# A change to a kernel

A Trainium2 kernel in Tile for eight cores. Each change is traced through the code before it is run; then its result is given, and at the end why.

## The inputs

From the reference program:

~~~python
D_MODEL = 2048
BATCH = 1
SEQ = 512
DEPTH = 1
D_MIX = D_MODEL
NSA_HEADS = 16
NSA_KV_GROUPS = 4
NSA_REP = NSA_HEADS // NSA_KV_GROUPS
HEAD_DIM = 64
NSA_WIDTH = NSA_HEADS * HEAD_DIM
GMLP_WIDTH = D_MIX - NSA_WIDTH
GMLP_GROUPS = 8
GMLP_GROUP_DIM = GMLP_WIDTH // GMLP_GROUPS
GMLP_CHUNK = 128
CMP_BLOCK = 32
CMP_STRIDE = 16
CMP_HIDDEN = 256
SEL_BLOCK = 64
SEL_TOPK = 16
WINDOW = 512
Q_BLOCK = 128
N_BRANCH = 3
Q_COLS = NSA_WIDTH
KV_COLS = NSA_KV_GROUPS * HEAD_DIM
GATE_COLS = NSA_HEADS * N_BRANCH
IN_COLS = Q_COLS + 6 * KV_COLS + GATE_COLS + 2 * GMLP_WIDTH
D_FF = 5632
CONV_WIDTH = 3
NORM_EPS = 1e-6
LN_EPS = 1e-5
NEG_BIG = -1e30
SEL_BIG = 1e9
kernel_name = "hybrid_nsa_gmlp_convffn"
_drawn_inputs = setup_float32
def setup_float32(seed: int = 0) -> dict:
    key = jax.random.key(0)
    ks = jax.random.split(key, 18)
    f32 = jnp.float32
    nrm = lambda k, shape, s: jax.random.normal(k, shape, f32) * s
    return {
        "x": nrm(ks[0], (BATCH, SEQ, D_MODEL), 1.0),
        "attn_norm_w": 1.0 + nrm(ks[1], (D_MODEL,), 0.02),
        "w_in": nrm(ks[2], (D_MODEL, IN_COLS), D_MODEL ** -0.5),
        "q_norm_w": 1.0 + nrm(ks[3], (HEAD_DIM,), 0.02),
        "k_norm_w": 1.0 + nrm(ks[4], (N_BRANCH, HEAD_DIM), 0.02),
        "cmp_pos": nrm(ks[5], (2, CMP_BLOCK, HEAD_DIM), 0.1),
        "cmp_w1": nrm(ks[6], (2, CMP_BLOCK * HEAD_DIM, CMP_HIDDEN), (CMP_BLOCK * HEAD_DIM) ** -0.5),
        "cmp_w2": nrm(ks[7], (2, CMP_HIDDEN, HEAD_DIM), CMP_HIDDEN ** -0.5),
        "gmlp_ln_w": 1.0 + nrm(ks[8], (GMLP_WIDTH,), 0.02),
        "gmlp_ln_b": nrm(ks[9], (GMLP_WIDTH,), 0.02),
        "spatial_w": nrm(ks[10], (GMLP_GROUPS, GMLP_CHUNK, GMLP_CHUNK), 0.5 * GMLP_CHUNK ** -0.5),
        "spatial_b": 1.0 + nrm(ks[11], (GMLP_GROUPS, GMLP_CHUNK), 0.1),
        "w_out": nrm(ks[12], (D_MIX, D_MODEL), D_MIX ** -0.5),
        "ffn_norm_w": 1.0 + nrm(ks[13], (D_MODEL,), 0.02),
        "w_up": nrm(ks[14], (D_MODEL, 2 * D_FF), D_MODEL ** -0.5),
        "conv_w": nrm(ks[15], (CONV_WIDTH, 2 * D_FF), CONV_WIDTH ** -0.5),
        "conv_b": nrm(ks[16], (2 * D_FF,), 0.02),
        "w_down": nrm(ks[17], (D_FF, D_MODEL), D_FF ** -0.5),
    }
def setup_float32(seed=0):
    import zlib
    import numpy as np
    out = dict(_drawn_inputs(seed))
    spreads = {}
    factors = {'attn_norm_w': 4.316,
     'q_norm_w': 8.0,
     'k_norm_w': 8.0,
     'gmlp_ln_w': 8.0,
     'gmlp_ln_b': 8.0,
     'ffn_norm_w': 4.065,
     'conv_b': 4.262}
    for name, (base, spread) in spreads.items():
        noise = np.random.default_rng([zlib.crc32(name.encode()), seed]).standard_normal(out[name].shape)
        drawn = base * np.exp(spread * noise) if base else spread * noise
        out[name] = jnp.asarray(drawn.astype(out[name].dtype))
    for name, factor in factors.items():
        out[name] = (out[name] * factor).astype(out[name].dtype)
    return out
def setup_inputs():
    return {k: jnp.asarray(v).astype(jnp.bfloat16) for k, v in setup_float32(0).items()}
~~~

## The kernel

This version passes the check below. Parts that the changes do not touch are left out, as marked.

~~~python
import numpy as np
import concourse.bass as bass
from concourse import mybir
AF = mybir.ActivationFunctionType
ALU = mybir.AluOpType
AX = mybir.AxisListType
BF = mybir.dt.bfloat16
F16 = mybir.dt.float16
F32 = mybir.dt.float32
EIGHT = ("core_a", "core_b", "hbm")
NEG = -1e30
C_G = (2.0 / np.pi) ** 0.5
def input_shard_spec():
    return {
        "w_out": (None, EIGHT),
        "w_down": (None, EIGHT),
        "spatial_w": (EIGHT, None, None),
        "spatial_b": (EIGHT, None),
        "gmlp_ln_w": (EIGHT,),
        "gmlp_ln_b": (EIGHT,),
        "ffn_norm_w": (EIGHT,),
    }
def _consts():
# ... lines 24 to 26 left out
    ident = np.eye(128, dtype=np.float32)
    mask_t = np.where(p[:, None] <= p[None, :], 0.0, NEG)
    tri = np.zeros((128, 512))
    tri[:, 384:] = np.where(p[None, :] <= p[:, None], 0.0, NEG)
    n = np.arange(32)
    t = np.arange(512)
    ok = (16 * n[None, :] + 31 <= t[:, None]) & (n[None, :] < 31)
    tc_ = np.where(ok, 0.0, NEG).reshape(4, 128, 32).transpose(1, 0, 2).reshape(128, 128)
    mct = np.full((128, 512), NEG)
# ... lines 36 to 49 left out
    s2 = (sl - s1.astype(np.float32)).astype(np.float16)
    qrows = np.repeat(np.stack([s1, s2], 1)[:, :, None], 512, axis=2)
    qrows = qrows.reshape(32, 512).astype(np.float16)
    par = np.stack([np.full((2, 128), v) for v in ([[0], [1]], [[1], [0]])]).astype(bf)
    pair = (p[:, None] % 64 == p[None, :] % 64).astype(np.float32)
    qrows = qrows.reshape(8, 2, 2, 512).transpose(0, 2, 1, 3).reshape(16, 1024)
    return pair, par, cb, ident.astype(np.float16), ident, krows, qrows
def kernel(tc, ins, outs):
    nc = tc.nc
    V, S, G, PE, SP = nc.vector, nc.scalar, nc.gpsimd, nc.tensor, nc.sync
# ... lines 60 to 65 left out
    ):
        def T(pool, shape, dt, name, **kw):
            return pool.tile(shape, dt, name=name, **kw)
        def PA(shape, dt=F32, tag="A"):
            ctr[0] += 1
            tot = 512 if dt == F32 else 1024
            t = ps.tile([128, tot], dt, name=f"ps{ctr[0]}", tag=tag)
            v = t[:, : int(np.prod(shape[1:]))]
            if len(shape) == 3:
                v = v.rearrange("p (a b) -> p a b", a=shape[1])
            if len(shape) == 4:
                v = v.rearrange("p (a b c) -> p a b c", a=shape[1], b=shape[2])
            return v
        def W(shape, dt, name, bufs=2, pool=None):
            ctr[0] += 1
            return (pool or wk).tile(shape, dt, name=f"{name}_{ctr[0]}", tag=name, bufs=bufs)
        mix = T(per, [128, 8, 4, 256], BF, "mix")
        mixA = [mix[:, :, 0], mix[:, :, 1]]
        mixB = [mix[:, :, 2], mix[:, :, 3]]
        x1g = [T(per, [128, 8, 2, 256], BF, f"x1g{h}") for h in range(2)]
        lng = T(per, [128, 8, 8], F32, "lng")
        ssg = [T(per, [128, 8, 2], F32, f"ssg{h}") for h in range(2)]
        ag0t = T(per, [128, 8, 3, 256], BF, "ag0")
        ag1t = [T(per, [128, 8, 2, 256], BF, f"ag1{h}") for h in range(2)]
        ag2t = T(per, [64, 8, 256], BF, "ag2")
        ag0f = ag0t[:].rearrange("p r t c -> p (r t c)").bitcast(F16)
        kvg = [ag0f[:, h * 2048 : h * 2048 + 2048].rearrange("p (r c) -> p r c", r=8) for h in range(2)]
        ag1f = ag1t[0][:].rearrange("p r t c -> p (r t c)").bitcast(F16)
        ccg = ag1f[0:64, 0:768].rearrange("p (r c) -> p r c", r=8)
        ag0 = [ag0t[:], mix[:, :, 0:3]]
        ag1 = [t[:] for t in ag1t]
        ag2 = [ag2t[:], mix[0:64, :, 3]]
        shared = [mix] + x1g + [lng] + ssg + [ag0t] + ag1t + [ag2t]
        cc_cm = tc.collective(
            replica_groups=[list(range(8))], shared_outs=[t[:] for t in shared], sems=24
        )
        cc = cc_cm.__enter__()
        sem = iter(cc.sems)
        def bcast(dst, src, pat):
            s = next(sem)
            inc = cc.remote_dma_broadcast_einops(dst, src, remote_sem=s, repeat=pat)
            return lambda: cc.wait_inc(s, inc, acquire=[dst])
        ET = mybir.EngineType
        ms = tc.manual_schedule(engines={ET.PE, ET.Activation, ET.DVE, ET.Pool, ET.SP})
        ms.__enter__()
        wo = T(per, [128, 16, 256], BF, "wo")
        wu1 = T(per, [128, 16, 768], BF, "wu1")
# ... lines 113 to 118 left out
        vr2 = T(per, [128, 128], BF, "vr2")
        vc1 = T(per, [128, 64], F32, "vc1")
        vc2 = T(per, [128, 64], F32, "vc2")
        identb, mask_t = cb[:, 0:128], cb[:, 128:256]
# ... lines 123 to 137 left out
        QA = T(wk, [128, 2, 512], F16, "QA")
        QB = T(wk, [128, 2, 512], F16, "QB")
        KS = T(wk, [128, 512], F16, "KS")
        KW = T(wk, [128, 512], F16, "KW")
        KC = T(wk, [128, 128], F16, "KC")
        xs = T(per, [128, 4, 256], BF, "xs")
        early_cm = tc.sbuf_pool(name="early", bufs=1)
        early = early_cm.__enter__()
# ... lines 146 to 148 left out
        sb_bc = T(early, [128, 128], BF, "sb_bc")
        wi = T(early, [128, 16, 582], BF, "wi")
        w1 = T(early, [128, 16, 256], BF, "w1")
        xTs = [
            x1g[i][:].rearrange("p r t c -> p (r t c)").bitcast(F16).rearrange("p (t k) -> p t k", k=8) for i in range(2)
        ]
        xo = T(early, [128, 1024], BF, "xo")
        xoT = [T(early, [128, 64, 8], F16, f"xoT{i}") for i in range(2)]
        pair = T(early, [128, 128], F32, "pair")
        wz = T(early, [128, 256], BF, "wz")
        def ld(dst, src):
            SP.dma_start(out=dst, in_=src)
        def wi_load(lo, off, n):
            ld(wi[:, :, lo : lo + n], win[:, :, bass.ds(off, n)])
        half_neg = T(per, [128, 8], F32, "half_neg")
        V.memset(wz[:], 0.0)
        V.memset(half_neg[:], -0.5)
        for i in range(2):
            ld(xo[64 * i : 64 * i + 64, :], x[0, bass.ds(pid * 64, 64), 1024 * i : 1024 * i + 1024])
        S.dma_start(out=id16[:], in_=d_i16[:, :])
        S.dma_start(out=vr1[0:16, :], in_=ins["attn_norm_w"].rearrange("(r c) -> r c", c=128))
        S.dma_start(out=pair[:], in_=d_pair[:, :])
        S.dma_start(out=vr1[35:36, :], in_=ins["gmlp_ln_w"].rearrange("(o d) -> o d", o=1))
        wact = T(per, [128, 1], BF, "wact")
        S.activation(wact[:], wz[:, 0:1], AF.Square)
        V.memset(QA[64:128], 0.0)
        V.memset(QB[0:64], 0.0)
        V.memset(KC[0:64, :], 0.0)
        V.memset(ones32[:], 1.0)
        V.memset(onesb[:], 1.0)
        gpid = G.partition_id()
        gpar = gpid % 2
        G.dma_start(
            out=vr1[16:32, :], in_=ins["cmp_pos"].rearrange("i (c l) d -> (i c) (l d)", l=2)[bass.ds(gpar * 16, 16), :]
        )
        for i in range(2):
            cs = slice(64 * i, 64 * i + 64)
# ... lines 186 to 193 left out
        def gate(ap):
            ld(scr[0:1, ntok[0] : ntok[0] + 1], ap if ap.dtype == BF else ap.bitcast(BF)[:, 0:1])
            ntok[0] += 1
        scr = T(per, [128, 64], BF, "scr")
        ntok = [0]
        last = []
        def bulk(dst, src):
            if len(last) >= 2:
                prev = last.pop(0)
                ld(scr[0:1, ntok[0] : ntok[0] + 1], prev)
                ntok[0] += 1
            ld(dst, src)
            d2 = dst[0:1]
            while len(d2.shape) > 2:
                d2 = d2[:, 0]
            last.append(d2[:, 0:1])
        def loads2():
            wi_load(192, pid * 128, 128)
            wi_load(320, pid * 6 + 2560, 6)
            ld(KS[64:128, :], d_kr[:, 0:512])
            ld(KW[0:64, :], d_kr[:, 512:1024])
            for k in range(0, 16, 8):
                ld(w1[:, k : k + 8], ins["cmp_w1"].rearrange("i (c p) n -> p i c n", p=128)[:, bass.ds(par, 1), k : k + 8])
            ld(w2[:], ins["cmp_w2"].rearrange("i (c p) n -> p i c n", p=128)[:, bass.ds(par, 1)])
            ld(KC[64:128, :], d_kr[:, 1024:1152])
            ld(cb[:], d_b[:, :])
            ld(QA[67:69], d_qr[bass.ds(pid * 2, 2), :].rearrange("s (a c) -> s a c", a=2))
            ld(QB[3:5], d_qr[bass.ds(pid * 2, 2), :].rearrange("s (a c) -> s a c", a=2))
        def loads2b():
            for k in range(0, 16, 8):
                ld(wi[:, k : k + 8, 326:454], win[:, k : k + 8, bass.ds(pid * 128 + 3632, 128)])
            ld(spw[:], ins["spatial_w"][0])
            ld(lnb_bc[:], ins["gmlp_ln_b"][:].partition_broadcast(128))
            ld(sb_bc[:], ins["spatial_b"].rearrange("o d -> (o d)").partition_broadcast(128))
            for k in range(0, 16, 8):
                ld(wi[:, k : k + 8, 454:582], win[:, k : k + 8, bass.ds(pid * 128 + 2608, 128)])
        wor = ins["w_out"].rearrange("(k p) n -> p k n", p=128)
        wup = ins["w_up"].rearrange("(k p) n -> p k n", p=128)
        def loads3():
            for q in (2, 3, 0, 1):
                bulk(wo[:, q * 4 : q * 4 + 4], wor[:, q * 4 : q * 4 + 4])
            ld(xs[:], x[0].rearrange("(b p) n -> p b n", p=128)[:, :, bass.ds(pid * 256, 256)])
            for q in range(4):
                for half in range(2):
                    bulk(
                        wu1[:, q * 4 : q * 4 + 4, half * 384 : half * 384 + 384],
                        wup[:, q * 4 : q * 4 + 4, bass.ds(pid * 704 + 5632 * half, 384)],
                    )
            late_small()
        def late_small():
            for half in range(2):
                o = pid * 704 + 5632 * half
                for w in range(3):
                    a = ins["conv_w"][w][bass.ds(o, 640)].rearrange("(r c) -> r c", c=128)
                    ld(vr2[w * 10 + half * 5 : w * 10 + half * 5 + 5, :], a)
                cs = slice(64 * half, 64 * half + 64)
                ld(vr2[30:33, cs], ins["conv_w"][:, bass.ds(o + 640, 64)])
                ld(vr2[33 + half * 5 : 38 + half * 5, :], ins["conv_b"][bass.ds(o, 640)].rearrange("(r c) -> r c", c=128))
                ld(vr2[43:44, cs], ins["conv_b"][bass.ds(o + 640, 64)].rearrange("(o c) -> o c", o=1))
            ld(id32[:], d_i32[:, :])
        def rsqrt(dst, ss, eps):
            n = ss.shape[-1]
            m_ = W([128, 8], F32, "rs", 4)
            V.tensor_scalar(m_[:, 0:n], ss, eps, None, ALU.add)
            G.tensor_tensor(dst, m_[:, 0:n], half_neg[:, 0:n], ALU.pow)
        CX = T(early, [128, 512], F16, "CX")
        VT = T(wk, [128, 4, 2, 65], F16, "VT")
        V.memset(VT[:], 1.0)
        VC = T(wk, [128, 65], F16, "VC")
        V.memset(VC[:], 0.0)
        V.memset(VC[0:32, 64:65], 1.0)
        uT = T(wk, [128, 512], F16, "uT")
# ... lines 266 to 284 left out
        def warm(n):
            p_ = PA([128, 512], tag="A")
            for _ in range(n):
                PE.matmul(p_[:, 0:256], wz[:, 0:128], wz[:], start=True, stop=True)
# ... lines 289 to 335 left out
        def blk_x(b, k):
            return xTs[k // 8][:, b * 128 : b * 128 + 128, k % 8]
        def proj_x(b, lo, hi):
            if lo == 0:
                pxs[b] = PA([128, 192])
            for k in range(lo, hi):
                PE.matmul(pxs[b], blk_x(b, k), wi[:, k, 0:192], start=k == 0, stop=k == 15)
        def proj_q(h):
            p_ = PA([128, 2, 134], tag="B")
            pqs[h] = p_
            for i in range(2):
                for k in range(16):
                    PE.matmul(p_[:, i], blk_x(2 * h + i, k), wi[:, k, 192:326], start=k == 0, stop=k == 15)
        def diags(r):
            out_ = []
            for i in range(4):
                t = W([128, 128], F16, "qkd", 8, early)
                V.tensor_scalar(t[:], id16[:], r[:, i : i + 1], None, ALU.mult)
                out_.append(t)
            return out_
        def stats(srcs):
            sq = W([128, 2, 128], BF, "qksq", 2, early)
            if len(srcs) == 1:
                S.activation(sq[:], srcs[0], AF.Square)
            else:
                for i, s_ in enumerate(srcs):
                    S.activation(sq[:, i], s_, AF.Square)
            ss_ = W([128, 4], F32, "qkss")
            V.tensor_reduce(ss_[:], sq[:].rearrange("p b (a d) -> p (b a) d", d=64), AX.X, ALU.add)
            r = W([128, 4], F32, "qkr")
            rsqrt(r[:], ss_[:], 64e-6)
            return r
        st_ = {}
        def cx1(h):
            r = stats([pxs[2 * h + i][:, 0:128] for i in range(2)])
            tx = W([128, 2, 128], F16, "tokx", 2, early)
            tcx = W([128, 2, 128], F16, "tokc", 2, early)
            for i in range(2):
                p_ = pxs[2 * h + i]
                S.copy(tx[:, i], p_[:, 0:128])
                V.tensor_copy(
                    tcx[:, i].rearrange("p (o d) -> p o d", o=2), p_[:, 128:192].unsqueeze(1).broadcast_to((128, 2, 64))
                )
            st_["x", h] = (r, tx, tcx)
        def cx2(h):
            r, tx, tcx = st_["x", h]
            d = diags(r)
            pk = PA([128, 4, 128], tag="B")
            for x_ in range(2):
                for i in range(2):
                    PE.matmul(pk[:, 2 * x_ + i], tx[:, i], d[2 * i + x_][:], start=True, stop=True)
            pc = PA([128, 2, 128], tag="B")
            for i in range(2):
                PE.matmul(pc[:, i], tcx[:, i], id16[:], start=True, stop=True)
            st_["x2", h] = (pk, pc)
        def cx3(h):
            pk, pc = st_["x2", h]
            hs = slice(h * 256, h * 256 + 256)
            S.copy(CX[:, hs], pc.rearrange("p b t -> p (b t)"))
            kp = W([128, 2, 128], F32, "kp", 2, early)
            for x_ in range(2):
                rows = slice(64 * x_, 64 * x_ + 64)
                V.tensor_scalar(kp[rows], pk[rows, 2 * x_ : 2 * x_ + 2], kcol[rows, 0:1], None, ALU.mult)
            for i in range(2):
                V.scalar_tensor_tensor(
                    pay[:, 2 * h + i], pxs[2 * h + i][:, 0:128], vc1[:, 36:37], kp[:, i], ALU.mult, ALU.add
                )
        def cq1(h):
            p_ = pqs[h]
            r = stats([p_[:, :, 0:128]])
            S.copy(tokq[h][:, :, 64:192], p_[:, :, 0:128])
            S.activation(gat[:, 2 * h : 2 * h + 2], p_[:, :, 128:134], AF.Tanh, scale=0.5)
            st_["q", h] = r
        def cq2(h):
            d = diags(st_["q", h])
            tq = tokq[h]
            pa = PA([128, 2, 2, 128], tag="B")
            pb = PA([128, 2, 2, 128], tag="B")
            for a in range(2):
                for i in range(2):
                    PE.matmul(pa[:, a, i], tq[:, i, 64 + 64 * a : 192 + 64 * a], d[2 * i + a][:], start=True, stop=True)
            for a in range(2):
                for i in range(2):
                    PE.matmul(pb[:, a, i], tq[:, i, 64 * a : 128 + 64 * a], d[2 * i + a][:], start=True, stop=True)
            hs = slice(h * 256, h * 256 + 256)
            S.activation(QA[0:64, :, hs], pa[0:64].rearrange("p a i t -> p a (i t)"), AF.Copy, scale=qw8_t[0:64, 0:1])
            V.tensor_scalar(
                QB[64:128, :, hs], pb[64:128].rearrange("p a i t -> p a (i t)"), qw8_t[64:128, 0:1], None, ALU.mult
            )
        def kv_in(h):
            hs = slice(h * 256, h * 256 + 256)
            S.copy(KS[0:64, hs], kvg[h][0:64, bass.ds(vslot, 1), :].rearrange("p o c -> p (o c)"))
            S.copy(KW[64:128, hs], kvg[h][64:128, bass.ds(vslot, 1), :].rearrange("p o c -> p (o c)"))
            S.copy(
                VT[:, 2 * h : 2 * h + 2, :, 0:64],
                kvg[h][:, bass.ds(vslot + 1, 1), :].rearrange("p o (b a d) -> p (o b) a d", b=2, a=2),
            )
        def gates():
            g = gat[:].rearrange("p b c -> p (b c)")
            G.tensor_scalar(g, g, 0.5, 0.5, ALU.mult, ALU.add)
        def proj_v(b):
            p_ = PA([128, 128])
            for k in range(16):
                PE.matmul(p_, blk_x(b, k), wi[:, k, 326:454], start=k == 0, stop=k == 15)
            S.activation(vg[:, b], p_, AF.Gelu_apprx_tanh, accum_out=lns[:, b, 0:1])
            j_ = W([128, 128], BF, "vsq", 2, early)
            S.activation(j_[:], vg[:, b], AF.Square, accum_out=lns[:, b, 1:2])
        ups_ = {}
        def proj_u():
            p_ = PA([128, 512])
            for k in range(16):
                PE.matmul(p_, wi[:, k, 454:582], xTs[k // 8][:, :, k % 8], start=k == 0, stop=k == 15)
            ups_["u"] = p_
        def post_u():
            p_ = ups_["u"]
            t = W([128, 512], F32, "gel", 1, early)
            S.activation(t[:], p_, AF.Square)
            V.tensor_scalar(t[:], t[:], C_G * 0.044715, C_G, ALU.mult, ALU.add)
            V.tensor_tensor(t[:], t[:], p_, ALU.mult)
            S.activation(t[:], t[:], AF.Tanh)
            V.scalar_tensor_tensor(uT[:], t[:], 1.0, p_, ALU.add, ALU.mult)
        def compress0():
            nn = 31
            blk = W([128, 16, 32], F16, "blk", 1, early)
            st_["blk"] = blk
            for half in range(2):
                rows = slice(64 * half, 64 * half + 64)
                ap = CX[rows, :].rearrange("p (n c l) -> p n c l", c=8, l=2)
                for ch in range(2):
                    G.tensor_tensor(
                        blk[rows, ch * 8 : ch * 8 + 8, 0:nn],
                        ap[:, ch : ch + nn, :, half].rearrange("p n c -> p c n"),
                        vc1[rows, 16 + 8 * ch : 24 + 8 * ch].unsqueeze(2).broadcast_to((64, 8, nn)),
                        ALU.add,
                    )
        def compress():
            nn = 31
            blk = st_["blk"]
            ph = PA([128, 2, 32], tag="B")
            st_["ph"] = ph
            for ct in range(2):
                for c in range(16):
                    PE.matmul(
                        ph[:, ct, 0:nn], w1[:, c, ct * 128 : ct * 128 + 128], blk[:, c, 0:nn],
                        start=c == 0, stop=c == 15,
                    )
        def compress1():
            S.activation(hidT[:, :, 0:31], st_["ph"][:, :, 0:31], AF.Gelu_apprx_tanh)
        def compress2():
            pk = PA([128, 64], tag="B")
            for ct in range(2):
                PE.matmul(pk, hidT[:, ct, :], w2[:, ct], start=ct == 0, stop=ct == 1)
            V.tensor_copy(kct[:, 0:64], pk)
            V.tensor_copy(kcx[0:32, 32:96], pk[0:32, :])
            j_ = W([128, 64], F32, "kcj", 1, early)
            ss = W([128, 1], F32, "kcss")
            S.activation(j_[:], pk, AF.Square, accum_out=ss[:])
            r = W([128, 1], F32, "kcr")
            rsqrt(r[:], ss[:], 64e-6)
            st_["c"] = r
        def compress3():
            r = st_["c"]
            d = W([128, 128], F16, "qkd", 8, early)
            V.tensor_scalar(d[:], id16[:], r[:, 0:1], None, ALU.mult)
            pt = PA([128, 128], tag="B")
            PE.matmul(pt, kct[:], d[:], start=True, stop=True)
            V.tensor_scalar(kcx[0:64, 0:32], pt[0:64, 0:32], vc1[0:64, 34:35], 8.0, ALU.mult, ALU.mult)
        def cc_in():
            S.copy(KC[0:64, 0:32], ccg[:, bass.ds(vslot, 1), 0:32].rearrange("p o c -> p (o c)"))
            S.copy(VC[0:32, 0:64], ccg[0:32, bass.ds(vslot + 1, 1), 32:96].rearrange("p o c -> p (o c)"))
        oT = [T(wk, [128, 256], BF, f"oT{h}") for h in range(2)]
        KQ = ((KS, QA), (KW, QB))
        def att_s(h, heads=(0, 1)):
            for a in heads:
                for i in range(2):
                    b = 2 * h + i
                    bs = slice(b * 128, b * 128 + 128)
                    nk = (b + 1) * 128
                    for br, (K, Q) in enumerate(KQ):
                        p_ = PA([128, 512], tag="B")
                        PE.matmul(p_[:, 0:nk], Q[:, a, bs], K[:, 0:nk], start=True, stop=True)
                        j_ = W([128, 512], BF, "sj", 3, early)
                        V.tensor_tensor_reduce(
                            out=j_[:, 0:nk], in0=p_[:, 0:nk], in1=trim[:, 512 - nk : 512], op0=ALU.add, op1=ALU.max,
                            scale=1.0, scalar=-3e38, accum_out=mx[h][:, a, i, br : br + 1],
                        )
        def att_sc(h):
            p_ = PA([128, 4, 32], tag="B")
            for a in range(2):
                for i in range(2):
                    b = 2 * h + i
                    bs = slice(b * 128, b * 128 + 128)
                    PE.matmul(p_[:, 2 * a + i], QA[:, a, bs], KC[:, 0:32], start=True, stop=True)
            t = W([128, 4, 32], F32, "scm", 2, early)
            tm = tcm[:, h * 64 : h * 64 + 64]
            for a in range(2):
                V.tensor_tensor(
                    t[:, 2 * a : 2 * a + 2].rearrange("p i n -> p (i n)"),
                    p_[:, 2 * a : 2 * a + 2].rearrange("p i n -> p (i n)"), tm, ALU.add,
                )
            V.tensor_reduce(mx[h][:, :, :, 2].rearrange("p a i -> p (a i)"), t[:], AX.X, ALU.max)
        def att_t(h):
            hs = slice(h * 256, h * 256 + 256)
            V.tensor_scalar(mt[h][:, :, :, 64:67], mx[h][:], -60000.0, -1.0, ALU.max, ALU.mult)
            V.tensor_scalar(mt[h][:, :, :, 0:3], mx[h][:], -60000.0, -1.0, ALU.max, ALU.mult)
            pm = PA([128, 4, 128], F16, tag="B")
            for a in range(2):
                for i in range(2):
                    PE.transpose(pm[:, 2 * a + i], mt[h][:, a, i], id16[:])
            S.copy(QA[64:67, :, hs], pm[64:67].rearrange("p (a i) q -> p a (i q)", a=2))
            V.tensor_copy(QB[0:3, :, hs], pm[0:3].rearrange("p (a i) q -> p a (i q)", a=2))
        PT = {}
        def att_e(h):
            blocks = (2 * h, 2 * h + 1)
            hs = slice(h * 256, h * 256 + 256)
            for a in range(2):
                for br, (K, Q) in enumerate(KQ):
                    pt = W([128, 4, 256], F16, "PT", 4)
                    PT[h, a, br] = pt
                    for j0 in range(0, 2 * h + 2, 2):
                        p_ = PA([128, 2, 256], tag="B")
                        for j in (j0, j0 + 1):
                            ks_ = K[:, j * 128 : j * 128 + 128]
                            o_ = p_[:, j - j0]
                            if j < blocks[0]:
                                PE.matmul(o_, ks_, Q[:, a, hs], start=True, stop=True)
                            elif j == blocks[0]:
                                PE.matmul(o_, ks_, Q[:, a, hs], start=True, stop=False)
                                PE.matmul(o_[:, 0:128], identb, mask_t, start=False, stop=True)
                            else:
                                bs = slice(blocks[1] * 128, blocks[1] * 128 + 128)
                                PE.matmul(o_[:, 0:128], ks_, Q[:, a, bs], start=True, stop=False)
                                PE.matmul(o_[:, 0:128], identb, mask_t, start=False, stop=True)
                        n = 512 if j0 < blocks[0] else 384
                        S.activation(
                            pt[:, j0 : j0 + 2].rearrange("p a b -> p (a b)")[:, 0:n],
                            p_.rearrange("p a b -> p (a b)")[:, 0:n], AF.Exp,
                        )
            p_ = PA([128, 2, 256], tag="B")
            for a in range(2):
                PE.matmul(p_[:, a], KC[:], QA[:, a, hs], start=True, stop=False)
                PE.matmul(p_[:, a], identb, mct[:, hs], start=False, stop=True)
            pt = W([128, 2, 256], F16, "PTc", 1)
            S.activation(pt[:], p_, AF.Exp)
            PT[h, 2] = pt
        def att_o(h):
            pos = []
            for i in range(2):
                b = 2 * h + i
                po = PA([128, 6, 65], tag="B")
                pos.append(po)
                for a in range(2):
                    for br in range(2):
                        for j in range(b + 1):
                            if j < 2 * h + 1:
                                l = PT[h, a, br][:, j, i * 128 : i * 128 + 128]
                            else:
                                l = PT[h, a, br][:, j, 0:128]
                            PE.matmul(po[:, 3 * a + 1 + br], l, VT[:, j, br], start=j == 0, stop=j == b)
                for a in range(2):
                    PE.matmul(po[:, 3 * a], PT[h, 2][:, a, i * 128 : i * 128 + 128], VC[:], start=True, stop=True)
            cfs = [W([128, 6], F32, "cf") for _ in range(2)]
            o1s = [W([128, 6, 64], F16, "o1", 2) for _ in range(2)]
            o2s = [W([128, 2, 64], F16, "o2") for _ in range(2)]
            for i in range(2):
                V.tensor_scalar(cfs[i][:], pos[i][:, :, 64], 1e-30, None, ALU.max)
            for i in range(2):
                V.reciprocal(cfs[i][:], cfs[i][:])
            for i in range(2):
                V.tensor_tensor(cfs[i][:], cfs[i][:], gat[:, 2 * h + i], ALU.mult)
            for i in range(2):
                V.tensor_tensor(
                    o1s[i][:], pos[i][:, :, 0:64], cfs[i][:].unsqueeze(2).broadcast_to((128, 6, 64)), ALU.mult
                )
            for i in range(2):
                ov = o1s[i][:].rearrange("p (a r) d -> p a r d", a=2)
                V.tensor_tensor(o2s[i][:], ov[:, :, 0], ov[:, :, 1], ALU.add)
            for i in range(2):
                ov = o1s[i][:].rearrange("p (a r) d -> p a r d", a=2)
                V.tensor_tensor(o2s[i][:], o2s[i][:], ov[:, :, 2], ALU.add)
            pT = PA([128, 2, 128], F16, tag="B")
            for i in range(2):
                PE.transpose(pT[:, i], o2s[i][:].rearrange("p a d -> p (a d)"), id16[:])
            S.copy(oT[h][:], pT.rearrange("p i t -> p (i t)"))
        wT = T(wk, [128, 128], F16, "wT")
        GC = T(wk, [128, 128], F32, "GC")
        def gmlp_setup():
            sm = W([128, 128], F16, "spm", 1, early)
            G.affine_select(sm[:], spw[:], pattern=[[-1, 128]], base=0, channel_multiplier=1, compare_op=ALU.is_ge, fill=0.0)
            p_ = PA([128, 128], F16, tag="B")
            PE.transpose(p_, sm[:], id16[:])
            V.tensor_copy(wT[:], p_)
            p2 = PA([128, 128], tag="B")
            PE.matmul(p2, lnb_bc[:], wT[:], start=True, stop=True)
            V.tensor_tensor(GC[:], p2, sb_bc[:], ALU.add)
            V.tensor_scalar(GC[:], GC[:], 0.5, None, ALU.mult)
        bT = [T(wk, [128, 256], BF, f"bT{h}") for h in range(2)]
        lnm = {}
        def gmlp_stats():
            st = W([128, 8], F32, "lst")
            V.tensor_reduce(st[:], lng[:].rearrange("p r c -> p c r"), AX.X, ALU.add)
            s3 = st[:].rearrange("p (b s) -> p b s", s=2)
            mu = T(wk, [128, 4], F32, "mu")
            V.tensor_scalar(mu[:], s3[:, :, 0], 1.0 / 1024, None, ALU.mult)
            mu2 = W([128, 4], F32, "mu2")
            V.tensor_tensor(mu2[:], mu[:], mu[:], ALU.mult)
            var = W([128, 4], F32, "var")
            V.scalar_tensor_tensor(var[:], s3[:, :, 1], 1.0 / 1024, mu2[:], ALU.mult, ALU.subtract)
            r = T(wk, [128, 4], F32, "lr")
            rsqrt(r[:], var[:], 1e-5)
            lnm["mu"], lnm["r"] = mu, r
        def gmlp():
            mu, r = lnm["mu"], lnm["r"]
            p_ = PA([128, 4, 128], tag="B")
            for b in range(4):
                vh = W([128, 128], F16, "vh")
                V.tensor_scalar(vh[:], vg[:, b], mu[:, b : b + 1], r[:, b : b + 1], ALU.subtract, ALU.mult)
                PE.matmul(p_[:, b], vh[:], wT[:], start=True, stop=True)
            t = W([128, 4, 128], F16, "gt", 1)
            V.scalar_tensor_tensor(
                t[:], p_, lnw_h[:, 0:1], GC[:].unsqueeze(1).broadcast_to((128, 4, 128)), ALU.mult, ALU.add
            )
            for h in range(2):
                V.tensor_tensor(
                    bT[h][:], t[:, 2 * h : 2 * h + 2].rearrange("p a b -> p (a b)"), uT[:, 256 * h : 256 * h + 256], ALU.mult
                )
        x1r = [T(per, [128, 2, 256], BF, f"x1r{h}") for h in range(2)]
        x1w = [T(wk, [128, 2, 256], BF, f"x1w{h}") for h in range(2)]
        sst = [T(wk, [128, 2], F32, f"sst{h}") for h in range(2)]
        sqx = {}
        def wout(h):
            sq = W([128, 2, 256], BF, "x1sq", 2)
            sqx[h] = sq
            for ct in range(2):
                p_ = PA([128, 256])
                cs = slice(ct * 128, ct * 128 + 128)
                for R in range(8):
                    PE.matmul(p_, wo[:, 8 + R, cs], mixB[h][:, R], start=R == 0, stop=False)
                for i in range(2):
                    PE.matmul(p_[:, i * 128 : i * 128 + 128], xs[:, 2 * h + i, cs], identb, start=False, stop=False)
                for R in range(8):
                    PE.matmul(p_, wo[:, R, cs], mixA[h][:, R], start=False, stop=R == 7)
                V.tensor_scalar(x1w[h][:, ct], p_, vc1[:, 38 + ct : 39 + ct], None, ALU.mult)
                S.activation(sq[:, ct], p_, AF.Square)
                S.copy(x1r[h][:, ct], p_)
        def x1ss(h):
            sq = sqx[h]
            p2 = PA([128, 2], tag="B")
            for i in range(2):
                for ct in range(2):
                    PE.matmul(p2[:, i : i + 1], sq[:, ct, i * 128 : i * 128 + 128], onesb[:, 0:1], start=ct == 0, stop=ct == 1)
            V.tensor_copy(sst[h][:], p2)
        R2 = [T(per, [128, 256], F32, f"R2{h}") for h in range(2)]
        def r2(h):
            s = W([128, 2], F32, "r2s")
            V.tensor_reduce(s[:], ssg[h][:].rearrange("p r c -> p c r"), AX.X, ALU.add)
            r = W([128, 2], F32, "r2r")
            rsqrt(r[:], s[:], 2048e-6)
            p_ = PA([128, 256], tag="B")
            for i in range(2):
                d = W([128, 128], F32, "r2d")
                V.tensor_scalar(d[:], id32[:], r[:, i : i + 1], 2048.0**0.5, ALU.mult, ALU.mult)
                PE.matmul(p_[:, i * 128 : i * 128 + 128], ones32[:], d[:], start=True, stop=True)
            V.tensor_copy(R2[h][:], p_)
        qw8_t = T(per, [128, 1], F32, "qw8")
        kcol = T(per, [128, 1], F32, "kcol")
        pv = PA([128, 64], F32, tag="B")
        PE.matmul(pv[:, 0:40], vr1[0:40, :], id16[0:40, 0:40], start=True, stop=True)
        V.tensor_copy(vc1[:, 0:40], pv[:, 0:40])
        lnw_h = T(per, [128, 1], F32, "lnw_h")
        V.tensor_scalar(lnw_h[:], vc1[:, 35:36], 0.5, None, ALU.mult)
        V.tensor_copy(qw8_t[:], vc1[:, 32:33])
        V.scalar_tensor_tensor(kcol[:], vc1[:, 33:34], 8.0, vc1[:, 37:38], ALU.mult, ALU.mult)
        warm(16)
        for b in range(4):
            proj_x(b, 0, 8)
        for b in range(2):
            proj_x(b, 8, 16)
        cx1(0)
        for b in range(2, 4):
            proj_x(b, 8, 16)
        cx2(0)
        cx1(1)
        cx3(0)
        w_k0 = bcast(kvg[0], pay[:, 0:2].rearrange("p b c -> p (b c)"), "R p c -> S p R c")
        gate(pay[0:1, 1, 0:1])
        loads2b()
        loads3()
        proj_q(0)
        cx2(1)
        cq1(0)
        cx3(1)
        w_k1 = bcast(kvg[1], pay[:, 2:4].rearrange("p b c -> p (b c)"), "R p c -> S p R c")
        w_k0()
        w_k1()
        compress0()
        proj_q(1)
        cq2(0)
        cq1(1)
        compress()
        kv_in(0)
        att_s(0, (0,))
        compress1()
        cq2(1)
        proj_v(0)
        proj_v(1)
        att_s(0, (1,))
        compress2()
        proj_v(2)
        proj_v(3)
        compress3()
        w_cc = bcast(ccg, kcx[:], "R p c -> S p R c")
        w_cc()
        w_ln = bcast(lng[:], lns[:].rearrange("p b s -> p (b s)"), "R p c -> S p R c")
        w_ln()
        gates()
        kv_in(1)
        att_s(1, (0,))
        cc_in()
        att_sc(0)
        att_sc(1)
        att_t(0)
        att_s(1, (1,))
        att_e(0)
        proj_u()
        gmlp_setup()
        gmlp_stats()
        att_t(1)
        att_o(0)
        w_a0 = bcast(mixA[0], oT[0][:], "R p c -> S p R c")
        w_a0()
        att_e(1)
        post_u()
        early_cm.__exit__(None, None, None)
        late_cm = tc.sbuf_pool(name="late", bufs=1)
        late = late_cm.__enter__()
        wu2 = T(late, [128, 16, 640], BF, "wu2")
        wd = T(late, [128, 40, 256], BF, "wd")
        wd5 = T(late, [128, 4, 256], BF, "wd5")
        tail = T(late, [128, 11, 2], BF, "tail")
        actp = [T(late, [128, 6, 256], BF, f"actp{h}") for h in range(2)]
        mg = [T(late, [128, 4, 256], BF, f"mg{h}") for h in range(2)]
        for half in range(2):
            for q in range(4):
                bulk(
                    wu2[:, q * 4 : q * 4 + 4, half * 256 : half * 256 + 256],
                    wup[:, q * 4 : q * 4 + 4, bass.ds(pid * 704 + 5632 * half + 384, 256)],
                )
        for half in range(2):
            bulk(wu2[:, :, 512 + 64 * half : 576 + 64 * half], wup[:, :, bass.ds(pid * 704 + 5632 * half + 640, 64)])
        wdr = ins["w_down"].rearrange("(r x) n -> r x n", r=8)
        for r_ in range(8):
            bulk(wd[:, r_ * 5 : r_ * 5 + 5, :], wdr[r_, 0:640, :].rearrange("(j p) n -> p j n", p=128))
        for half in range(2):
            SP.dma_start(
                out=wd5[64 * half : 64 * half + 64],
                in_=wdr.rearrange("(m t) x n -> t x m n", t=2)[half, 640:704],
            )
        V.memset(tail[:], 0.0)
        gmlp()
        w_b0 = bcast(mixB[0], bT[0][:], "R p c -> S p R c")
        w_b0()
        w_b1 = bcast(mixB[1], bT[1][:], "R p c -> S p R c")
        w_b1()
        att_o(1)
        w_a1 = bcast(mixA[1], oT[1][:], "R p c -> S p R c")
        w_a1()
        wout(0)
        w_x0 = bcast(x1g[0][:], x1w[0][:], "R p t c -> S p R t c")
        w_x0()
        wout(1)
        x1ss(0)
        w_s0 = bcast(ssg[0][:], sst[0][:], "R p c -> S p R c")
        w_s0()
        w_x1 = bcast(x1g[1][:], x1w[1][:], "R p t c -> S p R t c")
        w_x1()
        ms.__exit__(None, None, None)
        pv2 = PA([128, 64], F32, tag="B")
        PE.matmul(pv2[:, 0:44], vr2[0:44, :], id16[0:44, 0:44], start=True, stop=True)
        V.tensor_copy(vc2[:, 0:44], pv2[:, 0:44])
        ups = {}
        def vcol(w, ti):
            c = w * 10 + ti if ti < 10 else 30 + w
            return vc2[:, c : c + 1]
        def up_cols(j):
            if j < 3:
                return [(wu1, j * 128, 128), (wu1, 384 + j * 128, 128)]
            if j < 5:
                return [(wu2, (j - 3) * 128, 128), (wu2, 256 + (j - 3) * 128, 128)]
            return [(wu2, 512, 128)]
        def up_mm(h, j):
            cols = up_cols(j)
            n = len(cols)
            p_ = PA([128, n, 256])
            ups[h, j] = p_
            for i, (w, c, m_) in enumerate(cols):
                for k in range(16):
                    PE.matmul(p_[:, i], w[:, k, c : c + 128], x1g[h][:, k // 2, k % 2], start=k == 0, stop=k == 15)
        def up_post(h, j):
            n = 2 if j < 5 else 1
            p_ = ups[h, j]
            tl = [j, 5 + j] if n == 2 else [10]
            cv = []
            for i, ti in enumerate(tl):
                hb = W([128, 258], BF, "hb", 4, late)
                G.tensor_copy(hb[:, 0:2], tail[:, ti])
                V.tensor_tensor(hb[:, 2:258], p_[:, i], R2[h][:], ALU.mult)
                if h == 0:
                    G.tensor_copy(tail[:, ti], hb[:, 256:258])
                c = W([128, 256], BF, "cv", 4)
                V.tensor_scalar(c[:], hb[:, 0:256], vcol(0, ti), vc2[:, 33 + ti : 34 + ti], ALU.mult, ALU.add)
                V.scalar_tensor_tensor(c[:], hb[:, 1:257], vcol(1, ti), c[:], ALU.mult, ALU.add)
                V.scalar_tensor_tensor(c[:], hb[:, 2:258], vcol(2, ti), c[:], ALU.mult, ALU.add)
                cv.append(c)
            sg = W([128, 256], BF, "sg", 3, late)
            if n == 2:
                S.activation(sg[:], cv[0][:], AF.Silu)
                V.tensor_tensor(actp[h][:, j], sg[:], cv[1][:], ALU.mult)
            else:
                S.activation(sg[0:64], cv[0][0:64], AF.Silu)
                V.tensor_tensor(actp[h][0:64, j], sg[0:64], cv[0][64:128], ALU.mult)
        def ffn_up(h):
            waits = []
            for j in range(6):
                up_mm(h, j)
                if h == 0 and j == 0:
                    r2(0)
                    x1ss(1)
                    waits.append(bcast(ssg[1][:], sst[1][:], "R p c -> S p R c"))
                    waits[-1]()
                if h == 0 and j == 3:
                    r2(1)
                up_post(h, j)
                if j == 2:
                    waits.append(bcast(ag0[h], actp[h][:, 0:3], "R p t c -> S p R t c"))
                if j == 4:
                    waits.append(bcast(ag1[h], actp[h][:, 3:5], "R p t c -> S p R t c"))
                if j == 5:
                    waits.append(bcast(ag2[h], actp[h][0:64, 5], "R p c -> S p R c"))
            for w in waits[-3:]:
                w()
        def down(h):
# ... lines 878 to 880 left out
            for i in range(2):
# ... lines 882 to 889 left out
                for R in range(8):
                    for j in range(2):
                        PE.matmul(p_, ag1[h][:, R, j, bs], wd[:, R * 5 + 3 + j], start=False, stop=False)
                for ct in range(2):
                    PE.matmul(p_[:, ct * 128 : ct * 128 + 128], x1r[h][:, ct, bs], identb, start=False, stop=False)
                for m_ in range(4):
                    PE.matmul(p_, mg[h][:, m_, bs], wd5[:, m_], start=False, stop=m_ == 3)
                op = W([128, 256], BF, "outp", 2)
                V.tensor_copy(op[:], p_)
                dst = x1g[h][:].rearrange("p (i r) t c -> p i r (t c)", i=2)[:, i].rearrange("p r (t c) -> p (r t) c", t=2)
                w = bcast(dst, op[:], "R p c -> S p R c")
                w()
                SP.dma_start(
# ... lines 903 to 907 left out
        down(1)
        cc_cm.__exit__(None, None, None)
        late_cm.__exit__(None, None, None)
~~~

## The check

Each version is built for the chip and then run in the instruction-level simulator with its race detector on. The run must end, and the outputs must be finite and agree with the reference within bounds. A version can fail by a data race, a semaphore race, a deadlock, NaN or inf, wrong values, a read of memory that it has not written, or a refusal by the build. The simulator fills memory that was never written with NaN and refuses most reads of bytes that still belong to an earlier tile. Tile gives a tile its slot at its first write; tiles of one tag take their slots in the order in which the code first writes them, while other ready work may be reordered; a deadlock over slots is found when the kernel is built.

## Change 1, to the kernel above

~~~diff
--- before.py
+++ after.py
@@ -97,7 +97,7 @@
         ag2 = [ag2t[:], mix[0:64, :, 3]]
         shared = [mix] + x1g + [lng] + ssg + [ag0t] + ag1t + [ag2t]
         cc_cm = tc.collective(
-            replica_groups=[list(range(8))], shared_outs=[t[:] for t in shared], sems=24
+            replica_groups=[list(range(8))], shared_outs=[t[:] for t in shared], sems=26
         )
         cc = cc_cm.__enter__()
         sem = iter(cc.sems)
@@ -170,7 +170,7 @@
         S.dma_start(out=pair[:], in_=d_pair[:, :])
         S.dma_start(out=vr1[35:36, :], in_=ins["gmlp_ln_w"].rearrange("(o d) -> o d", o=1))
         wact = T(per, [128, 1], BF, "wact")
-        S.activation(wact[:], wz[:, 0:1], AF.Square)
+        S.activation(wact[:], wz[:, 0:1], AF.Gelu_apprx_tanh)
         V.memset(QA[64:128], 0.0)
         V.memset(QB[0:64], 0.0)
         V.memset(KC[0:64, :], 0.0)
@@ -426,6 +426,7 @@
             hs = slice(h * 256, h * 256 + 256)
             S.copy(KS[0:64, hs], kvg[h][0:64, bass.ds(vslot, 1), :].rearrange("p o c -> p (o c)"))
             S.copy(KW[64:128, hs], kvg[h][64:128, bass.ds(vslot, 1), :].rearrange("p o c -> p (o c)"))
+        def vt_in(h):
             S.copy(
                 VT[:, 2 * h : 2 * h + 2, :, 0:64],
                 kvg[h][:, bass.ds(vslot + 1, 1), :].rearrange("p o (b a d) -> p (o b) a d", b=2, a=2),
@@ -441,19 +442,13 @@
             j_ = W([128, 128], BF, "vsq", 2, early)
             S.activation(j_[:], vg[:, b], AF.Square, accum_out=lns[:, b, 1:2])
         ups_ = {}
-        def proj_u():
-            p_ = PA([128, 512])
-            for k in range(16):
-                PE.matmul(p_, wi[:, k, 454:582], xTs[k // 8][:, :, k % 8], start=k == 0, stop=k == 15)
-            ups_["u"] = p_
+        def proj_u(lo, hi):
+            if lo == 0:
+                ups_["u"] = PA([128, 512])
+            for k in range(lo, hi):
+                PE.matmul(ups_["u"], wi[:, k, 454:582], xTs[k // 8][:, :, k % 8], start=k == 0, stop=k == 15)
         def post_u():
-            p_ = ups_["u"]
-            t = W([128, 512], F32, "gel", 1, early)
-            S.activation(t[:], p_, AF.Square)
-            V.tensor_scalar(t[:], t[:], C_G * 0.044715, C_G, ALU.mult, ALU.add)
-            V.tensor_tensor(t[:], t[:], p_, ALU.mult)
-            S.activation(t[:], t[:], AF.Tanh)
-            V.scalar_tensor_tensor(uT[:], t[:], 1.0, p_, ALU.add, ALU.mult)
+            S.activation(uT[:], ups_["u"], AF.Gelu_apprx_tanh)
         def compress0():
             nn = 31
             blk = W([128, 16, 32], F16, "blk", 1, early)
@@ -628,7 +623,6 @@
             p2 = PA([128, 128], tag="B")
             PE.matmul(p2, lnb_bc[:], wT[:], start=True, stop=True)
             V.tensor_tensor(GC[:], p2, sb_bc[:], ALU.add)
-            V.tensor_scalar(GC[:], GC[:], 0.5, None, ALU.mult)
         bT = [T(wk, [128, 256], BF, f"bT{h}") for h in range(2)]
         lnm = {}
         def gmlp_stats():
@@ -676,6 +670,7 @@
                 for R in range(8):
                     PE.matmul(p_, wo[:, R, cs], mixA[h][:, R], start=False, stop=R == 7)
                 V.tensor_scalar(x1w[h][:, ct], p_, vc1[:, 38 + ct : 39 + ct], None, ALU.mult)
+                bcast(x1g[h][:, :, ct], x1w[h][:, ct], "R p c -> S p R c")()
                 S.activation(sq[:, ct], p_, AF.Square)
                 S.copy(x1r[h][:, ct], p_)
         def x1ss(h):
@@ -703,7 +698,7 @@
         PE.matmul(pv[:, 0:40], vr1[0:40, :], id16[0:40, 0:40], start=True, stop=True)
         V.tensor_copy(vc1[:, 0:40], pv[:, 0:40])
         lnw_h = T(per, [128, 1], F32, "lnw_h")
-        V.tensor_scalar(lnw_h[:], vc1[:, 35:36], 0.5, None, ALU.mult)
+        V.tensor_copy(lnw_h[:], vc1[:, 35:36])
         V.tensor_copy(qw8_t[:], vc1[:, 32:33])
         V.scalar_tensor_tensor(kcol[:], vc1[:, 33:34], 8.0, vc1[:, 37:38], ALU.mult, ALU.mult)
         warm(16)
@@ -731,41 +726,51 @@
         compress0()
         proj_q(1)
         cq2(0)
+        kv_in(0)
         cq1(1)
         compress()
-        kv_in(0)
-        att_s(0, (0,))
+        att_s(0)
         compress1()
+        compress2()
         cq2(1)
+        kv_in(1)
         proj_v(0)
-        proj_v(1)
-        att_s(0, (1,))
-        compress2()
-        proj_v(2)
-        proj_v(3)
         compress3()
         w_cc = bcast(ccg, kcx[:], "R p c -> S p R c")
         w_cc()
+        proj_v(1)
+        att_s(1, (0,))
+        proj_v(2)
+        proj_v(3)
         w_ln = bcast(lng[:], lns[:].rearrange("p b s -> p (b s)"), "R p c -> S p R c")
         w_ln()
-        gates()
-        kv_in(1)
-        att_s(1, (0,))
+        gmlp_setup()
         cc_in()
+        att_s(1, (1,))
+        proj_u(0, 8)
         att_sc(0)
         att_sc(1)
+        proj_u(8, 16)
         att_t(0)
-        att_s(1, (1,))
+        att_t(1)
+        post_u()
         att_e(0)
-        proj_u()
-        gmlp_setup()
+        vt_in(0)
+        att_e(1)
+        vt_in(1)
         gmlp_stats()
-        att_t(1)
+        gates()
         att_o(0)
         w_a0 = bcast(mixA[0], oT[0][:], "R p c -> S p R c")
         w_a0()
-        att_e(1)
-        post_u()
+        gmlp()
+        w_b0 = bcast(mixB[0], bT[0][:], "R p c -> S p R c")
+        w_b0()
+        att_o(1)
+        w_a1 = bcast(mixA[1], oT[1][:], "R p c -> S p R c")
+        w_a1()
+        w_b1 = bcast(mixB[1], bT[1][:], "R p c -> S p R c")
+        w_b1()
         early_cm.__exit__(None, None, None)
         late_cm = tc.sbuf_pool(name="late", bufs=1)
         late = late_cm.__enter__()
@@ -792,23 +797,11 @@
                 in_=wdr.rearrange("(m t) x n -> t x m n", t=2)[half, 640:704],
             )
         V.memset(tail[:], 0.0)
-        gmlp()
-        w_b0 = bcast(mixB[0], bT[0][:], "R p c -> S p R c")
-        w_b0()
-        w_b1 = bcast(mixB[1], bT[1][:], "R p c -> S p R c")
-        w_b1()
-        att_o(1)
-        w_a1 = bcast(mixA[1], oT[1][:], "R p c -> S p R c")
-        w_a1()
         wout(0)
-        w_x0 = bcast(x1g[0][:], x1w[0][:], "R p t c -> S p R t c")
-        w_x0()
         wout(1)
         x1ss(0)
         w_s0 = bcast(ssg[0][:], sst[0][:], "R p c -> S p R c")
         w_s0()
-        w_x1 = bcast(x1g[1][:], x1w[1][:], "R p t c -> S p R t c")
-        w_x1()
         ms.__exit__(None, None, None)
         pv2 = PA([128, 64], F32, tag="B")
         PE.matmul(pv2[:, 0:44], vr2[0:44, :], id16[0:44, 0:44], start=True, stop=True)
@@ -829,8 +822,10 @@
             p_ = PA([128, n, 256])
             ups[h, j] = p_
             for i, (w, c, m_) in enumerate(cols):
-                for k in range(16):
-                    PE.matmul(p_[:, i], w[:, k, c : c + 128], x1g[h][:, k // 2, k % 2], start=k == 0, stop=k == 15)
+                for n_, k in enumerate((*range(0, 16, 2), *range(1, 16, 2))):
+                    PE.matmul(
+                        p_[:, i], w[:, k, c : c + 128], x1g[h][:, k // 2, k % 2], start=n_ == 0, stop=n_ == 15
+                    )
         def up_post(h, j):
             n = 2 if j < 5 else 1
             p_ = ups[h, j]
~~~

### Trace

1. The hunks in order.
 - `sems=24` becomes 26.
 - The warm-up `wact` activation uses Gelu.
 - `kv_in` is split: the VT copy becomes `vt_in`.
 - `proj_u(lo, hi)` fills one tag A PSUM tile in two calls.
 - `post_u` becomes a single Gelu from PSUM into `uT`, and tag "gel" goes.
 - The 0.5 leaves `GC` and `lnw_h`.
 - `wout` sends `x1g[h][:, :, ct]` per `ct`; `w_x0` and `w_x1` go.
 - The main sequence is reordered: `kv_in`, `att_s`, `compress2`, `gmlp_setup`, `att_t`, `att_e`, `vt_in`, `gates`, `att_o` and `gmlp` all move.
 - `up_mm` runs k over evens, then odds.

2. Semaphores. Each `bcast` call takes one `next(sem)`. The old printed calls are 11 in the main sequence, 1 for `ssg[1]`, 3 for each h in `ffn_up` (6), and one per i per h in `down` (4), which is 22 against 24. The new code drops two and adds four (2 h by 2 ct), giving 24 against 26. The margin of two is unchanged, so left-out lines are as well served as before. Every call has its own semaphore, so no two calls share a wait.

3. Is the `wout` send legal and ordered? The source `x1w[h][:, ct]` is [128, 256] and the destination `x1g[h][:, :, ct]` is [128, 8, 256], the same shapes as `mixA[0] = mix[:, :, 0]` with `oT`. The write `V.tensor_scalar(x1w[h][:, ct], ...)` comes just before the send. The acquire covers the strided slice, and the two slices together cover every `x1g[h][:, k // 2, k % 2]` that `up_mm` reads.

4. `x1g` also holds `xTs`. Can a peer overwrite `xTs` while this core still projects? A peer's `x1w` needs all R of `mixA[h]`, including this core's `oT[0]`. That follows `att_o(0)` on PE, and `proj_u(8, 16)` stands before it on PE. The PSUM page of the Trainium skill states that matmuls start and complete in program order, so those reads have ended. The chain closes through the `w_a0` semaphore.

5. The arithmetic of the 0.5. Formerly `uT` was (tanh + 1) times u, twice the Gelu, and both `lnw_h` and `GC` carried 0.5. Now `uT` is the Gelu itself and both factors are whole, so `t * uT` is unchanged. ScalarE reads PSUM and writes fp16 to SBUF, which is legal. In `up_mm`, `start=n_ == 0` falls on k=0 and `stop=n_ == 15` on k=15, and all 16 k occur once.

6. Reads of Q and K. `att_s(0)` follows `cq2(0)` and `kv_in(0)`. `att_s(1, ...)` follows `cq2(1)` and `kv_in(1)`. `QA[64:67]` must still be zero when maxima are taken: `att_s(1, (1,))`, `att_sc(0)` and `att_sc(1)` all precede `att_t(0)` and `att_t(1)`. `mx[1]` is complete before `att_t(1)`. `VT` is filled by `vt_in(0)` and `vt_in(1)` before `att_o(0)`. `gates()` precedes `att_o(0)`.

7. `compress()` now holds `ph` (tag B) across eight `att_s(0)` tiles rather than four. Can PE starve? `compress1` is the releasing ScalarE instruction, and `att_s` puts nothing on ScalarE. It can run as soon as the `ph` matmuls end, so the slot comes back. No cycle there.

8. Now the move of `att_e(1)` ahead of `att_o(0)`. The probability tiles come from `pt = W([128, 4, 256], F16, "PT", 4)`, four slots in tag PT, and `pt = W([128, 2, 256], F16, "PTc", 1)`, one slot. No hunk alters either count. `att_e(0)` fills (a, br) = (0,0), (0,1), (1,0), (1,1): PT tiles 1 to 4, and PTc tile 1. Their only readers are the matmuls of `att_o(0)`: `PT[h, a, br][:, j, ...]` and `PT[h, 2][:, a, ...]`.

9. In the old order `att_o(0)` came before `att_e(1)`, so all five were free. In the new order the sequence is `att_e(0)`, `vt_in(0)`, `att_e(1)`, `vt_in(1)`, `gmlp_stats()`, `gates()`, `att_o(0)`. The first trip of `att_e(1)`, a=0 and br=0, has j0=0: PE writes a tag B tile, then the Exp must write PT tile 5. All four slots belong to tiles with readers still ahead, so this Exp waits for `att_o(0)` matmuls on PE.

10. Can PE reach those matmuls while the Exp is held? `att_e(1)` asks for B tiles as follows: `range(0, 4, 2)` gives 2 per (a, br), so 8 over the four pairs, plus one for the compressed branch, 9 in all. Each is released by its Exp. The Exps for (0,0) write PT tile 5, and every later one writes tile 6, 7, 8 or PTc tile 2, all without a slot. Thus none of the nine B tiles can be released before `att_o(0)` runs. PSUM has eight 2 KiB banks per partition, each of these tiles takes one whole bank, and tag A needs banks too (four `pxs` tiles are live together). B therefore has at most four banks, and fewer than nine under any split. PE stops at a B tile inside `att_e(1)`.

11. Could a reordering save it by running `att_o(0)` first? The block lies within `tc.manual_schedule` with PE and Activation named. Even if other ready work could move, `att_o(0)` starts with `po = PA([128, 6, 65], tag="B")`, and tiles of one tag are first written in code order. `po` stands behind the nine B tiles of `att_e(1)`. So `po` needs those nine, they need the Exps, the Exps need PT slots, and PT slots need the matmuls into `po`. The cycle is closed and depends on no timing.

12. Does any later code matter first? `vt_in(1)`, the reordered broadcasts and the `late` pool all stand behind this point. The early phase, up to `att_e(0)`, shows no fault in steps 2 to 7. The left-out lines (pool sizes, parts of `down`) cannot enlarge tag PT, whose count is in the `W` call, nor give PSUM a ninth bank.

13. Weighing. The semaphore count, the aliasing of `x1g` with `xTs`, the scale factors and the `ph` hold all close. The slot cycle between PT, tag B and `att_o(0)` is certain on every schedule and arises at build time, before any value can be produced. The forecast is a deadlock over slots.

Verdict before the run: it deadlocks (chance of passing: 4 in 100).

### Result

The version deadlocked.

~~~text
concourse.bass_interp.DeadlockException: Deadlock detected!
Tile PT_132_960 (needed by I-964, InstActivation from kernel.py::565) is waiting for a slot of tag 'PT' of pool 'wk' (bufs=4); all of that tag's slots are held by PT_122_924, PT_124_931, PT_126_938, PT_128_945.
Tile ps139_983 (needed by I-984, InstMatmult from kernel.py::556) is waiting for a slot of tag 'B' of pool 'ps' (bufs=4); all of that tag's slots are held by ps133_961, ps134_965, ps136_972, ps137_976.
If the tiles on a line above must be live at the same time, raise bufs= for their tag or give some of them another tag.
Core 0, ins I-970, InstActivation from kernel.py::565 deadlocked waiting for instruction I-964, InstActivation from kernel.py::565 to start in instruction I-970
Core 0, ins I-975, InstActivation from kernel.py::565 deadlocked waiting for instruction I-964, InstActivation from kernel.py::565 to start in instruction I-975
Core 0, ins I-985, InstMatmult from kernel.py::556 deadlocked waiting for instruction I-984, InstMatmult from kernel.py::556 to start in instruction I-985
Core 0, ins I-986, InstActivation from kernel.py::565 deadlocked waiting for instruction I-984, InstMatmult from kernel.py::556 to complete in instruction I-986
Core 0, ins I-986, InstActivation from kernel.py::565 deadlocked waiting for instruction I-985, InstMatmult from kernel.py::556 to complete in instruction I-986
Core 0, ins I-986, InstActivation from kernel.py::565 deadlocked waiting for instruction I-975, InstActivat
~~~

## Trying a fix

Steps 8 to 11 found this. In the message, `PT_132_960`, wanted by Exp I-964, is the fifth PT tile; the four holders are those of `att_e(0)`. `ps139_983`, wanted by I-984, finds all four tag B slots held inside `att_e(1)`. The printed message ends mid-line. Running `att_o(0)` before `att_e(1)` frees PT and PTc without more SBUF.

~~~diff
--- before.py
+++ after.py
@@ -757,5 +757,4 @@
         att_e(0)
         vt_in(0)
-        att_e(1)
         vt_in(1)
         gmlp_stats()
@@ -764,4 +763,5 @@
         w_a0 = bcast(mixA[0], oT[0][:], "R p c -> S p R c")
         w_a0()
+        att_e(1)
         gmlp()
         w_b0 = bcast(mixB[0], bT[0][:], "R p c -> S p R c")
~~~

The matmuls of `att_o(0)` now precede the first Exp of `att_e(1)`, so four PT slots and one PTc slot suffice, and each tag B tile is released by an Exp that can run. `vt_in(0)`, `vt_in(1)` and `gates()` still precede `att_o(0)`. No space total or semaphore count rises. The remaining risk is a fault hidden behind the deadlock, in the split `x1g` sends or the later `vt_in` reads of `kvg`; the traced orders of both close. Chance of passing: 84 in 100.

The patched version passed the check.

The pass confirms that the cycle is gone and that the check finds no second fault behind it; the patched version was not run on a chip. The patch cures the fault and gives up issuing `att_e(1)` ahead of `att_o(0)`. More slots for `PT` and `PTc` would keep that order, if SBUF has room. "the traced orders of both close" is too wide: step 6 puts `vt_in` before `att_o(0)`, but no step sets its `kvg` reads against peers' `ag0` sends.

## Why change 1 failed

The deciding rule comes from the message and the stated check: a tile takes its slot at first write, a slot stays held until its tile's last reader, and tiles of one tag are first written in code order. Before the change the same `W` counts were enough, because `att_o(0)` stood before `att_e(1)` and read out the earlier probability tiles first.

On a chip. The build stops while the instructions are being ordered, so no program exists and nothing reaches a chip.

The trace in hindsight. The forecast was right, and steps 8 to 11 decided it. The recount of step 10 holds: two B tiles for each of four pairs plus one make nine, and PE stops at the fifth. Step 7's eight `att_s(0)` tiles against four also recounts. Step 10 inferred "at most four banks" for B, as the pool lines are left out; the message prints bufs=4. Step 2's totals rest partly on left-out lines of `down` and the calls around it. The deadlock settled the doubt of step 11: no reordering rescued the build. It said nothing of the run-time orders and values in steps 2 to 6; the pass of the patched version, which keeps the lines they treat, agrees with them.

To carry over. When a producer call is moved ahead of the consumer of its previous call's tiles, count the live tiles of each tag against its bufs, then check whether the engine that must run the consumer can get past the instructions and tiles that the blocked producer puts in front of it.
